# A change to a kernel

A Trainium2 kernel in raw Bass. Each change is traced through the code before it is run; then its result is given, and at the end why.

## The inputs

From the reference program:

~~~python
D_MODEL = 1024
BATCH = 1
SEQ = 512
DEPTH = 2
DEC_BATCH = 8
DEC_SEQ = 1
PAST_LEN = 256
PAGE_SIZE = 128
D_PLE = 256
N_AB_LAYERS = (DEPTH + 1) // 2
N_C_LAYERS = DEPTH // 2
H_A = 8
HD_A = 64
D_A = H_A * HD_A
D_B = D_MODEL - D_A
CONV_B = 3
D_RNN = D_MODEL
N_BLK_C = 8
BS_C = D_RNN // N_BLK_C
CONV_C = 4
LRU_C = 8.0
D_FF = 2816
Q_BLOCK = 128
N_NORMS = 7
EPS = 1e-6
NEG = -1e30
D_IN_AB = 3 * D_A + H_A + 3 * D_B
AB_SPLITS = (D_A, 2 * D_A, 3 * D_A, 3 * D_A + H_A, 3 * D_A + H_A + D_B, 3 * D_A + H_A + 2 * D_B)
kernel_name = 'fox_conv_rglru_hybrid_step'
~~~

The reference program's inputs, by name, type and shape:

~~~text
x_prompt: float32 [1, 512, 1024]
x_sample: float32 [8, 1, 1024]
p_prompt: float32 [2, 1, 512, 256]
p_sample: float32 [2, 8, 1, 256]
cache_k: float32 [20, 1, 128, 8, 64]
cache_v: float32 [20, 1, 128, 8, 64]
cache_logf: float32 [20, 1, 128, 8]
state_conv_b: float32 [8, 1, 2, 512]
state_conv_c: float32 [8, 1, 3, 1024]
state_h_c: float32 [8, 1, 1024]
page_table: int32 [8, 2]
norms: float32 [2, 7, 1024]
ffn1_wi: float32 [2, 1024, 5632]
ffn1_wo: float32 [2, 2816, 1024]
ffn2_wi: float32 [2, 1024, 5632]
ffn2_wo: float32 [2, 2816, 1024]
ple_w_pe: float32 [2, 256, 1024]
ple_w_pg: float32 [2, 1024, 1024]
ab_w_in: float32 [1, 1024, 3080]
ab_b_f: float32 [1, 8]
ab_conv_w: float32 [1, 3, 512]
ab_w_out: float32 [1, 1024, 1024]
c_w_in: float32 [1, 1024, 2048]
c_conv_w: float32 [1, 4, 1024]
c_conv_b: float32 [1, 1024]
c_w_rg: float32 [1, 8, 128, 128]
c_b_rg: float32 [1, 1024]
c_w_ig: float32 [1, 8, 128, 128]
c_b_ig: float32 [1, 1024]
c_lam: float32 [1, 1024]
c_w_out: float32 [1, 1024, 1024]
~~~

## The kernel

This version passes the check below. Parts that the changes do not touch are left out, as marked.

~~~python
import math
from contextlib import ExitStack
import numpy as np
import concourse.bass as bass
from concourse import mybir
F32 = mybir.dt.float32
F32R = mybir.dt.float32r
I32 = mybir.dt.int32
ALU = mybir.AluOpType
ACT = mybir.ActivationFunctionType
AXX = mybir.AxisListType.X
P = 128
D = 1024
KC = D // P
SEQ, DEC = 512, 8
TOK = SEQ + DEC
# ... lines 17 to 20 left out
HID = (14, FT - 14)
HEADS, HD = 8, 64
AC = HEADS * HD // P
D_A = HEADS * HD
# ... lines 25 to 27 left out
PAGES, PAGE = 2, 128
PAST = PAGES * PAGE
BH = DEC * HEADS
# ... lines 31 to 37 left out
RING = 4
STEPS = DEC * PAGES // RING
PARAMS = {}
_at = 0
for _name, _n in (("norm", DEPTH * NN * KC), ("bf", 1), ("convb_w", CB * AC), ("convc_w", CC * KC),
                  ("convc_b", KC), ("b_rg", KC), ("b_ig", KC), ("lam", KC),
                  ("state_b", AC * (CB - 1) * DEC), ("state_c", KC * (CC - 1) * DEC), ("h0", KC * DEC)):
# ... lines 45 to 54 stand in the diff
C_TILES = [("xr", 4), ("gates", 0), ("xr", 5), ("gates", 1), ("xr", 6), ("gates", 2), ("xr", 7), ("gates", 3),
           ("gt", 2), ("gates", 4), ("gt", 3), ("gates", 5), ("gt", 4), ("gates", 6), ("gt", 5), ("gates", 7),
           ("gt", 6), ("gt", 7)]
LAST_PAIRS = ("out23", "out45", "out67")
SUBS = 4 * DEPTH
# ... lines 60 to 84 left out
def make_plan():
# ... lines 86 to 144 left out
    def ab(s):
        w = ("ab_w_in", 0, 0, KC)
        f0 = 3 * D_A
        gate0, c0, x0 = (f0 + HEADS + n * D_A for n in range(3))
# ... lines 149 to 213 left out
PLAN = make_plan()
# ... lines 215 to 221 left out
def trunk(nc, weights, params_d, const_d, x_d, p_d, kpages_d, vpages_d, lfpages_d, table_d,
          y_o, k_o, v_o, logf_o, cx_o, cbstate_o, xr_o, ccstate_o, h_o):
    J, U = PLAN.job, PLAN.unit
# ... lines 225 to 229 left out
    with ctx:
        def sb(name, shape, dt=F32):
            return ctx.enter_context(nc.sbuf_tensor(name, shape, dt))
        def sem(name):
            return ctx.enter_context(nc.semaphore(name))
        def overlay(*groups):
            made, most = [], 0
            for group in groups:
                with ExitStack() as own:
                    made += [own.enter_context(nc.sbuf_tensor(n, s, dt)) for n, s, dt in group]
                    most = max(most, sum(4 * math.prod(s[1:]) for _, s, _ in group))
            sb("under_" + groups[0][0][0], [P, (most + 63) // 4])
            return made
        x = sb("x", [P, KC, TOK])
        act_hi = sb("act_hi", [P, KC, TOK], F32R)
        act_lo = sb("act_lo", [P, KC, TOK], F32R)
        w_hi = [sb(f"w_hi{i}", [P, UNIT], F32R) for i in range(SLOTS)]
        w_raw, w_lo = zip(*(overlay([(f"raw{i}", [P, UNIT], F32)], [(f"w_lo{i}", [P, UNIT], F32R)])
# ... lines 248 to 250 left out
        const = sb("const", [P, N_CONST])
        mean_of = sb("mean_of", [P, P])
        one = sb("one", [P, 1])
# ... lines 254 to 264 left out
        xr_tail = sb("xr_tail", [P, KC, CC - 1 + DEC])
        h_tail = sb("h_tail", [P, KC, 1 + DEC])
        y, ring, v_tok, xi = overlay(
            [("y", [P, KC, TOK], F32)],
            [("ring", [P, RING, D_A], F32), ("v_tok", [P, QB, D_A], F32)],
            [("xi", [P, KC, TOK], F32)])
# ... lines 271 to 277 stand in the diff
            [("p_raw", [P, PLE_K, TOK], F32), ("p_hi", [P, PLE_K, TOK], F32R), ("p_lo", [P, PLE_K, TOK], F32R),
             ("sig", [P, KC, TOK], F32)],
            [("q", [P, AC, TOK], F32), ("k", [P, AC, TOK], F32), ("v", [P, AC, TOK], F32),
             ("conv", [P, AC, TOK], F32), ("sc", [P, QB, SEQ], F32), ("pt", [P, QB, SEQ], F32),
# ... lines 282 to 291 stand in the diff
        gs, us = [m[:, 0, :] for m in gu], [m[:, 1, :] for m in gu]
# ... lines 293 to 301 stand in the diff
            return params[0:parts, at:at + n]
        def gain(s, which, c, scaled=False):
            src = half_norm if scaled else params
            at = ((s // 4) * NN + which) * KC + c
            return src[:, at:at + 1]
# ... lines 307 to 324 left out
        def acc_of(name):
            return acc[PLAN.acc[J[name]]]
# ... lines 327 to 341 left out
        quarter_loaded = [[sem(f"quarter_loaded{n}_{i}") for i in range(3)] + [raw_loaded[n]] for n in range(2)]
# ... lines 343 to 347 left out
        lf_loaded = sem("lf_loaded")
        hi_ready, lo_ready = sem("hi_ready"), sem("lo_ready")
        acc_ready = sem("acc_ready")
# ... lines 351 to 353 left out
        table_set = sem("table_set")
# ... lines 355 to 370 left out
        qbd_zero, qbd_ready, kqbd_ready = sem("qbd_zero"), sem("qbd_ready"), sem("kqbd_ready")
        dscores_ready, dexp_ready, dprobs_ready = sem("dscores_ready"), sem("dexp_ready"), sem("dprobs_ready")
# ... lines 373 to 379 left out
        dve_order, act_order = sem("dve_order"), sem("act_order")
# ... lines 381 to 385 left out
        def wait_job(eng, name_or_j):
            j = J[name_or_j] if isinstance(name_or_j, str) else name_or_j
            eng.wait_ge(acc_ready, j + 1)
        def wait_drained(eng, name):
            eng.wait_ge(drained[PLAN.acc[J[name]]], PLAN.turn[J[name]] + 1)
        def drains(ins, name):
            ins.then_inc(drained[PLAN.acc[J[name]]], 1)
# ... lines 393 to 410 left out
        def _(sp):
# ... lines 412 to 423 left out
            for n in range(2, n_units):
                at, size = PLAN.units[n][1:3]
                if n >= SLOTS:
                    sp.wait_ge(acc_ready, last_job[n - SLOTS] + 1)
# ... lines 428 to 434 left out
        def _(pool):
            pool.memset(mean_of[:, :], 1.0 / D).then_inc(consts_made, 1)
            pool.memset(one[:, :], 1.0).then_inc(consts_made, 1)
            pool.memset(eps[:, :], EPS).then_inc(consts_made, 1)
            pool.wait_ge(in_x[KC - 1], 16)
            pool.dma_start(const[:, :], const_d).then_inc(in_const, 16)
            pool.dma_start(table[:, :], table_d).then_inc(in_table, 16)
            def store(out, src):
                pool.dma_start(out, src).then_inc(stored, 16)
                count[0] += 16
            count = [0]
            for s in range(SUBS):
                if s % 4 == 3:
                    wait_job(pool, f"{s - 1}.out67.1")
# ... lines 449 to 455 stand in the diff
                        at = step % STEPS * RING
                        pages = [pool.value_load(table[0:1, n:n + 1], min_val=0, max_val=kpages_d.shape[0] - 1)
                                 for n in range(at, at + RING)]
                        if step:
                            before = step - 2 if step > STEPS else step - 1
                            wait_job(pool, f"{s}.dec_{'so'[before // STEPS]}{before % STEPS}")
                        for i, page in enumerate(pages):
                            pool.dma_start(ring[:, i, :], src[bass.ds(page, 1), :, :]
                                           .rearrange("a p n -> (a p) n")).then_inc(ring_loaded, 16)
                    def gather_spare(step):
# ... lines 466 to 468 left out
                        if step > STEPS + 1:
                            wait_job(pool, f"{s}.dec_o{step - STEPS - 2}")
                        for i, page in enumerate(pages):
                            whole = vpages_d[bass.ds(page, 1), :, :].rearrange("a p n -> (a p) n")
                            if i < RING - 1:
                                pool.dma_start((xsum, ysum, rs_post)[i][:, 0:D_A], whole).then_inc(spare_loaded, 16)
                            else:
# ... lines 476 to 487 stand in the diff
                        pool.dma_start(ckb[:, h % 2, :], ch_rows[h:h + 1, :].broadcast_to([P, SEQ]))\
                            .then_inc(row_loaded[h % 2], 16)
                    def swap_halves(c):
                        qc, kc = swapped(c)
                        for r in range(2):
                            src, dst = slice(HD * r, HD * (r + 1)), slice(HD * (1 - r), HD * (2 - r))
                            pool.dma_start(kc[dst, 0:SEQ], k[src, c, 0:SEQ]).then_inc(swapped_loaded[c], 16)
                            pool.dma_start(qc[dst, 0:SEQ], q[src, c, 0:SEQ]).then_inc(swapped_loaded[c], 16)
# ... lines 496 to 545 left out
        def _(act):
            order = [0]
            def chained(ins):
                order[0] += 1
                ins.then_inc(act_order, 1)
                act.wait_ge(act_order, order[0])
# ... lines 552 to 568 left out
            def statistics(name, rs):
                wait_job(act, name)
                drains(nc.scalar.activation(two(rs[:, :]), tile_of(J[name]), ACT.Sqrt, bias=eps[:, 0:1]), name)
# ... lines 572 to 599 left out
            def root(name, rs, half):
                wait_job(act, name)
                drains(nc.scalar.activation(cols(rs, half), acc_of(name)[:, 0, 0:HALF], ACT.Sqrt, bias=eps[:, 0:1]), name)
# ... lines 603 to 700 left out
            def attention(s):
# ... lines 702 to 712 left out
                def token_rows(kb):
                    name = f"{s}.vt{kb}"
                    wait_job(act, name)
                    drains(nc.scalar.activation(v_tok[:, kb:kb + 2, :], acc_of(name)[:, :, :], ACT.Copy), name)
# ... lines 717 to 725 left out
                for h in range(HEADS):
                    if h == 2:
                        act.wait_ge(dscores_ready, 1)
                        nc.scalar.activation(ds[:, :], ds[:, :], ACT.Exp, bias=dnmx[:, 0:1],
                                             accum_out=dden[:, 0:1]).then_inc(dexp_ready, 1)
                    for kb in (0, 2):
# ... lines 732 to 737 left out
                        drains(nc.scalar.activation(pt[:, kb + 1, (kb + 1) * P:SEQ], a[:, 1, (kb + 1) * P:SEQ], ACT.Copy),
# ... lines 739 to 753 left out
                    drains(nc.scalar.activation(out[:, P:3 * P], a[HD:P, 0, P:3 * P], ACT.Copy), name)
# ... lines 755 to 764 left out
            def recurrent(s):
# ... lines 766 to 772 left out
                def gates(c):
# ... lines 774 to 779 left out
                    drains(nc.scalar.activation(two(tr[:, :]), tile_of(J[name]), ACT.Tanh, scale=0.5,
# ... lines 781 to 786 left out
                    drains(nc.scalar.activation(two(ti[:, :]), tile_of(J[name]), ACT.Tanh, scale=0.5,
# ... lines 788 to 858 left out
                nc.scalar.activation(h_tail[:, :, :], xi[:, :, SEQ - 1:TOK], ACT.Copy).then_inc(h_kept, 1)
# ... lines 860 to 884 left out
        def _(dve):
            order = [0]
            def chained(ins):
                order[0] += 1
                ins.then_inc(dve_order, 1)
                dve.wait_ge(dve_order, order[0])
            def done(name):
                if name in REFILL:
# ... lines 893 to 895 left out
                    if n == HALVED:
                        at = size // 2
                        dve.wait_ge(half_hi, 1)
                        nc.vector.tensor_tensor(w_lo[n % SLOTS][:, 0:at], raw(n, at),
                                                w_hi[n % SLOTS][:, 0:at].bitcast(F32), ALU.subtract).then_inc(half_lo, 1)
                    dve.wait_ge(hi_ready, n + 1)
                    nc.vector.tensor_tensor(w_lo[n % SLOTS][:, at:size], raw(n, size)[:, at:size],
                                            w_hi[n % SLOTS][:, at:size].bitcast(F32), ALU.subtract).then_inc(lo_ready, 1)
# ... lines 904 to 916 left out
            def split_quarter(n, i):
# ... lines 918 to 922 left out
                nc.vector.tensor_tensor(w_lo[n][:, part], raw(n)[:, part], w_hi[n][:, part].bitcast(F32),
                                        ALU.subtract).then_inc(quarter_lo if i < 3 else lo_ready, 1)
# ... lines 925 to 936 left out
            def low(s, c):
                dve.wait_ge(acth_ready, act_count(s, 0, c))
                nc.vector.scalar_tensor_tensor(out=act_lo[:, c, :], in0=x[:, c, :], scalar=pre_gain(s, c),
                                               in1=act_hi[:, c, :].bitcast(F32), op0=ALU.mult,
                                               op1=ALU.subtract).then_inc(actl_ready, 1)
# ... lines 942 to 974 left out
            def add_whole(s, c):
# ... lines 976 to 978 left out
                nc.vector.tensor_tensor(xsum[:, :], xsum[:, :], xsq[c % 2][:, :], ALU.add).then_inc(xsum_added, 1)
            def embed(s, m):
# ... lines 981 to 983 left out
                drains(nc.vector.tensor_tensor(two(sig[:, m, :]), tile_of(J[name]), two(sig[:, m, :]), ALU.mult), name)
            def embedded(s, m):
                wait_drained(dve, f"{s}.pe{m}")
                nc.vector.tensor_tensor(x[:, m, :], x[:, m, :], sig[:, m, :], ALU.add).then_inc(ple_x, 1)
# ... lines 988 to 1002 left out
            def low_half(s, half, c):
                dve.wait_ge(acth_ready, act_count(s, half, c))
                nc.vector.scalar_tensor_tensor(out=cols(act_lo[:, c, :], half), in0=cols(x[:, c, :], half),
                                               scalar=pre_gain(s, c), in1=cols(act_hi[:, c, :], half).bitcast(F32),
                                               op0=ALU.mult, op1=ALU.subtract).then_inc(actl_ready, 1)
            def add_two(s, half, n):
# ... lines 1009 to 1011 left out
                nc.vector.tensor_tensor(xsum[:, :], xsum[:, :], pair_square(n)[:, :], ALU.add).then_inc(xsum_added, 1)
            def fold_sum(s, half):
                dve.wait_ge(xsum_added, added_count(s, 4 * half + 3))
                nc.vector.tensor_tensor(cols(xsum, 0), cols(xsum, 0), cols(xsum, 1), ALU.add).then_inc(xsum_added, 1)
            def first_drain(s, u, half):
                name = f"{s}.first{u}.{half}"
                wait_job(dve, name)
                src, rs = tile_of(J[name]), both(rs_pre, half)
                if s == S_AB and u < 2:
                    drains(nc.vector.scalar_tensor_tensor(out=half_of(q[:, 2 * u:2 * u + 2, :], half), in0=src,
# ... lines 1022 to 1031 left out
                drains(nc.vector.tensor_tensor(half_of(out, half), src, rs, ALU.mult), name)
            def conv_gates(s, c):
# ... lines 1034 to 1042 left out
                for j in range(CC - 1):
                    back = CC - 1 - j
                    ins = nc.vector.scalar_tensor_tensor(out=out[:, back:SEQ], in0=u[:, 0:SEQ - back],
# ... lines 1046 to 1050 left out
            def begin(s):
# ... lines 1052 to 1103 left out
                if s % 4 == 3:
                    dve.wait_ge(ph_ready, s // 4 + 1)
                    nc.vector.tensor_tensor(p_lo[:, :, :], p_raw[:, :, :], p_hi[:, :, :].bitcast(F32),
                                            ALU.subtract).then_inc(pl_ready, 1)
# ... lines 1108 to 1115 left out
            def scaled(out, name):
                wait_job(dve, name)
                drains(nc.vector.tensor_tensor(two(out), tile_of(J[name]), two(rs_pre[:, :]), ALU.mult), name)
            def hidden(s, j):
# ... lines 1120 to 1122 left out
                row = j if j < HID[0] else j - HID[0]
# ... lines 1124 to 1140 left out
            def out_pair(s, pair):
# ... lines 1142 to 1145 left out
                drains(nc.vector.tensor_tensor(out, tile_of(J[name]), out, ALU.add) if IS_FFN(s) else
                       nc.vector.tensor_copy(out, tile_of(J[name])), name)
            def add_square(s):
                dve.wait_ge(ysq_ready, KC * POSTS.index(s + 1) + 2)
                nc.vector.tensor_tensor(ysum[:, :], ysum[:, :], ysq[1], ALU.add).then_inc(ysum_added, 1)
# ... lines 1151 to 1158 left out
            def outputs(s):
                for m in range(2):
# ... lines 1161 to 1163 left out
                    drains(nc.vector.tensor_tensor(out, tile_of(J[name]), out, ALU.add) if IS_FFN(s) else
# ... lines 1165 to 1179 left out
            def ffn(s):
# ... lines 1181 to 1189 left out
                for m in range(KC):
                    name = f"{s}.part{m}"
                    wait_job(dve, name)
                    drains(nc.vector.tensor_copy(two(y[:, m, :]), tile_of(J[name])), name)
                    done(name)
                for j in range(HID[0], FT):
                    hidden(s, j)
                outputs(s)
            def attention(s):
# ... lines 1199 to 1209 stand in the diff
                wait_job(dve, name)
                drains(nc.vector.tensor_tensor(two(z), acc_of(name)[0:HEADS, :, 0:HALF], two(rs_pre[0:HEADS, :]),
                                               ALU.mult), name)
                wait_drained(dve, name)
                nc.vector.tensor_scalar(z, z, par("bf", 0, 1, HEADS), None, ALU.add).then_inc(f_z, 1)
                done(name)
                dve.wait_ge(f_exp, 1)
                dve.wait_ge(f_z, 1)
                def last_keys():
# ... lines 1219 to 1238 stand in the diff
                                               op1=ALU.add).then_inc(f_log, 1)
                dve.wait_ge(f_log, 1)
                chained(nc.vector.memset(t[1][0:HEADS, :], 1.0))
                nc.vector.tensor_tensor_scan(ch[:, :], t[1][0:HEADS, 0:SEQ], logf[:, 0:SEQ], 0.0,
                                             ALU.mult, ALU.add).then_inc(f_ch, 1)
# ... lines 1244 to 1250 left out
                drains(nc.vector.tensor_copy(cq[:, :, :], acc_of(name)[:, 0, 0:QB * HEADS]
                                             .rearrange("p (a h) -> p a h", a=QB)), name)
                wait_drained(dve, name)
                def softmax(h):
                    for qb in range(QB):
# ... lines 1256 to 1263 left out
                        ins = nc.vector.scalar_tensor_tensor(
                            out=sc[:, qb, 0:w], in0=acc_of(name)[:, qb % 2, 0:w], scalar=cq[:, qb, h:h + 1],
                            in1=ckb[:, h % 2, 0:w], op0=ALU.add, op1=ALU.subtract)
                        if qb % 2:
                            drains(ins, name)
# ... lines 1269 to 1280 left out
                def short_conv(m):
# ... lines 1282 to 1284 left out
                    for tile in "cx":
                        wait_drained(dve, f"{s}.{tile}{m}")
                    chained(nc.vector.tensor_tensor(u[:, :], u[:, :], t[1][:, :], ALU.mult))
                    nc.vector.tensor_copy(cx_tail[:, m, :], u[:, SEQ - CB + 1:TOK]).then_inc(cx_ready, 1)
                    chained(nc.vector.tensor_scalar(out, u[:, :], w(CB - 1), None, ALU.mult))
                    for j in range(CB - 1):
                        back = CB - 1 - j
                        chained(nc.vector.scalar_tensor_tensor(out=out[:, SEQ:TOK], in0=st(j), scalar=w(j),
                                                               in1=out[:, SEQ:TOK], op0=ALU.mult, op1=ALU.add))
                        chained(nc.vector.scalar_tensor_tensor(out=out[:, back:SEQ], in0=u[:, 0:SEQ - back],
                                                               scalar=w(j), in1=out[:, back:SEQ],
                                                               op0=ALU.mult, op1=ALU.add))
# ... lines 1297 to 1316 stand in the diff
                    chained(nc.vector.reciprocal(dden[:, :], dden[:, :]))
                    chained(nc.vector.tensor_scalar(ds[:, :], ds[:, :], dden[:, 0:1], None, ALU.mult))
                    nc.vector.tensor_scalar(dsn[:, :], same_b, ds[:, PAST:PAST + 1], None, ALU.mult)\
                        .then_inc(dprobs_ready, 1)
                def decode_probs():
# ... lines 1322 to 1328 stand in the diff
                    wait_drained(dve, name)
                def decode_out(i):
                    name = f"{s}.dec_o{i}"
                    wait_job(dve, name)
                    n = DEC // STEPS
                    a = acc_of(name)[:, 0, 0:n * AC * 2].rearrange("p (b c r) -> p c b r", b=n, c=AC)
                    for r in range(2):
                        rows = slice(HD * r, HD * (r + 1))
                        ins = nc.vector.tensor_tensor(q[rows, :, SEQ + n * i:SEQ + n * (i + 1)], a[rows, :, :, r],
# ... lines 1338 to 1340 left out
                    drains(ins, name)
# ... lines 1342 to 1381 left out
            def recurrent(s):
                def conv_lo(c):
                    dve.wait_ge(xch_ready, c + 1)
                    nc.vector.tensor_tensor(xc_lo[:, c % 4, :], xi[:, c, :], xc_hi[:, c % 4, :].bitcast(F32),
                                            ALU.subtract).then_inc(xcl_ready, 1)
                def gates(c):
# ... lines 1388 to 1390 left out
                    nc.vector.scalar_tensor_tensor(out=lru_v[:, c, :], in0=a2[:, :], scalar=1.0, in1=th[:, :],
                                                   op0=ALU.add, op1=ALU.mult).then_inc(v_ready, 1)
                    wait_drained(dve, f"{s}.i{c}")
                    nc.vector.scalar_tensor_tensor(out=xi[:, c, :], in0=ti[:, :], scalar=1.0, in1=xi[:, c, :],
                                                   op0=ALU.add, op1=ALU.mult).then_inc(xi_ready, 1)
                def last_drain(out, kind, c):
                    scaled(out[:, c, :], f"{s}.{kind}{c}")
                def scan(c):
# ... lines 1399 to 1402 left out
                    nc.vector.tensor_tensor_scan(xi[:, c, 0:SEQ], lru_a[:, c, 0:SEQ], lru_v[:, c, 0:SEQ], 0.0,
                                                 ALU.mult, ALU.add).then_inc(hs_ready, 1)
# ... lines 1405 to 1509 left out
        def _(pe):
            def claim(j):
                if PLAN.turn[j]:
                    pe.wait_ge(drained[PLAN.acc[j]], PLAN.turn[j])
                return acc[PLAN.acc[j]]
# ... lines 1515 to 1524 left out
            def tile(name, n, ks, at, inp, wait=None, width=P, after=None):
                j = J[name]
                a = claim(j)
                for c in range(ks):
                    if wait is not None:
                        wait(c)
                    ins = chunk(a, n % SLOTS, at(c), *inp(c), c == 0, c == ks - 1, width)
                    if after is not None:
                        after(c)
                ins.then_inc(acc_ready, 1)
# ... lines 1535 to 1541 left out
            def k_outer(jobs, units, inp, wait_hi, wait_lo, chunks=range(KC), before_last=lambda: None):
# ... lines 1543 to 1558 left out
                for c in chunks:
# ... lines 1560 to 1570 left out
                    for n in tiles:
                        ins = product(n, c, w_hi, lo, False, c == chunks[-1])
                        if c == chunks[-1]:
                            ins.then_inc(acc_ready, 1)
            def mean_half(name, parts):
# ... lines 1576 to 1579 left out
                ins.then_inc(acc_ready, 1)
# ... lines 1581 to 1587 left out
            def half_pair(name, unit, half, inp, wait_hi=None, wait_lo=None, before=None):
# ... lines 1589 to 1607 left out
                ins.then_inc(acc_ready, 1)
# ... lines 1609 to 1629 left out
            def begin_whole(s):
                n = U[f"{s}.in0"]
                def pre():
# ... lines 1633 to 1637 left out
                    ins.then_inc(acc_ready, 1)
# ... lines 1639 to 1667 left out
            def mixer_out(s, n0, chunks, order, inp=act_in):
# ... lines 1669 to 1671 left out
                def halves(i, w, part, start, stop):
                    c = chunks[i]
                    for m in range(2):
# ... lines 1675 to 1677 left out
                        if stop:
                            ins.then_inc(acc_ready, 1)
                def third(i, w, part, start, stop):
# ... lines 1681 to 1684 left out
                    if stop:
                        ins.then_inc(acc_ready, 1)
# ... lines 1687 to 1700 left out
            def attention(s):
                begin(s, "q0")
                n = U[f"{s}.f"]
                wait_unit(n)
                tile(f"{s}.f", n, KC, lambda c: c * HEADS, act_in, width=HEADS)
                pair(s, ["k2", "k3"], "k2")
                def column_tile(name, unit, second, after=None):
# ... lines 1708 to 1729 stand in the diff
                        claim(J[f"{s}.dec_o{i}"])
                        wait_drained(pe, f"{s}.dec_p")
                        if i % 2:
                            pe.wait_ge(spare_loaded, 16 * (RING + 1) * (i // 2 + 1))
                        else:
                            pe.wait_ge(ring_loaded, 16 * RING * (STEPS + i // 2 + 1))
                    a = acc_of(f"{s}.dec_o{i}")
                    r = part // 2 * PAGES
                    b = (i * RING + r) // PAGES
# ... lines 1739 to 1751 stand in the diff
                column_tile("v1", "v0", 1, with_keys(0))
                column_tile("v2", "v2", 0)
                column_tile("v3", "v2", 1)
                def token_rows(kb):
                    a = claim(J[f"{s}.vt{kb}"])
# ... lines 1757 to 1762 left out
                    ins.then_inc(acc_ready, 1)
                def decay_column():
# ... lines 1765 to 1769 left out
                    ins.then_inc(acc_ready, 1)
                def scores(h):
                    r, c = h % 2, h // 2
                    own = slice(HD * r, HD * (r + 1)), q[:, c, :], k[:, c, :]
                    other = slice(HD * (1 - r), HD * (2 - r)), *swapped(c)
                    pe.wait_ge(swapped_loaded[c], 64)
                    for qb in range(QB):
                        if qb % 2 == 0:
                            a = claim(J[f"{s}.s{h}.{qb}"])
                        rows, queries, keys = other if qb % 2 else own
                        ins = nc.tensor.matmul(a[:, qb % 2, 0:(qb + 1) * P], queries[rows, qb * P:(qb + 1) * P],
# ... lines 1781 to 1801 stand in the diff
                    ins.then_inc(acc_ready, 1)
                def transposes(h):
                    pe.wait_ge(probs_ready, QB * (h + 1))
                    for kb in range(QB):
                        if kb % 2 == 0:
                            a = claim(J[f"{s}.pt{h}.{kb}"])
# ... lines 1808 to 1810 left out
                        if kb % 2:
                            ins.then_inc(acc_ready, 1)
# ... lines 1813 to 1820 left out
                for h in range(HEADS):
                    if h < AC:
                        column_tile(f"c{h}", f"cx{h}", 0, with_keys(h + 1) if h < 3 else
                                    lambda c: decode_probs() if c == 4 else None)
# ... lines 1825 to 1832 stand in the diff
                    if h < MIX_HEAD:
                        transposes(h)
                    if h + 1 < HEADS:
                        scores(h + 1)
                    a = claim(J[f"{s}.pv{h}"])
                    wait_drained(pe, f"{s}.pt{h}.0")
                    if h == 0:
                        wait_drained(pe, f"{s}.vt0")
                        wait_drained(pe, f"{s}.vt2")
# ... lines 1842 to 1852 left out
                    ins.then_inc(acc_ready, 1)
                mixer_out(s, 0, [*range(AC, KC), *range(AC)], [("halves", i) for i in range(KC)] + [("third", i) for i in range(KC)])
            def recurrent(s):
                begin(s, "xr0")
                for kind, c in C_TILES:
                    n = U[f"{s}.{'ri' if kind == 'gates' else kind}{c // 2 * 2}"]
                    wait_unit(n)
                    if kind == "gates":
                        pe.wait_ge(xcl_ready, c + 1)
                        for i, gate in enumerate("ri"):
                            a = claim(J[f"{s}.{gate}{c}"])
                            chunk(a, n % SLOTS, (2 * (c % 2) + i) * P, xc_hi[:, c % 4, :], xc_lo[:, c % 4, :], True, True)\
                                .then_inc(acc_ready, 1)
# ... lines 1866 to 1886 left out
def kernel(**inputs):
# ... lines 1888 to 1893 left out
    def by_chunk(m):
# ... lines 1895 to 1899 left out
    for _, at, size, (array, layer, k0, ks, ranges) in PLAN.units:
# ... lines 1901 to 1903 left out
    blocks = {
# ... lines 1905 to 1908 left out
        "b_ig": by_chunk(a["c_b_ig"][0]), "lam": by_chunk(a["c_lam"][0]),
        "state_b": by_chunk(a["state_conv_b"][:, 0]).transpose(0, 3, 2, 1),
        "state_c": by_chunk(a["state_conv_c"][:, 0]).transpose(0, 3, 2, 1),
        "h0": by_chunk(a["state_h_c"][:, 0]).transpose(0, 2, 1),
    }
    params = np.concatenate([blocks[n].reshape(P, -1) for n in PARAMS], axis=1)
# ... lines 1915 to 1923 stand in the diff
    k_pages = a["cache_k"][:, 0].reshape(pages, PAGE, AC, P).transpose(0, 3, 2, 1).reshape(pages, P, D_A)
    v_pages = a["cache_v"][:, 0].reshape(pages, PAGE, D_A)
    lf_pages = a["cache_logf"][:, 0].transpose(0, 2, 1)
    host = {"weights": stream, "params": params, "const": const, "x": feature_major(tokens), "p": p,
            "k_pages": k_pages, "v_pages": v_pages, "lf_pages": lf_pages,
            "table": a["page_table"].reshape(1, DEC * PAGES)}
# ... lines 1930 to 1946 left out
    logf, cx, xr, h = o["logf"].T, tokens_of(o["cx"]), tokens_of(o["xr"]), tokens_of(o["h"])
# ... lines 1948 to 1958 left out
~~~

## The check

Each version is built for the chip and then run in the instruction-level simulator with its race detector on. The run must end, and the outputs must be finite and agree with the reference within bounds. A version can fail by a data race, a semaphore race, a deadlock, NaN or inf, wrong values, a read of memory that it has not written, or a refusal by the build. The simulator fills memory that was never written with NaN and refuses most reads of bytes that still belong to an earlier tile.

## Change 1, to the kernel above

~~~diff
--- before.py
+++ after.py
@@ -45,10 +45,11 @@
     PARAMS[_name] = (_at, _n)
     _at += _n
 N_PARAMS = _at
-IDENT, MASK, SAME_B, TO_BH, TO_ROWS = 0, P, 2 * P, 2 * P + DEC, 2 * P + DEC + BH
+ROWS = P // AC
+IDENT, MASK, SAME_B, TO_BH, TO_ROWS = 0, P, 2 * P, 2 * P + DEC, 3 * P + DEC
 N_CONST = TO_ROWS + AC * P
 def head_jobs(h):
-    return [["dec_s1", "c0", "vt0", "vt2", "x0"], ["dec_s2", "c1", "x1"], ["dec_s3", "c2", "dec_t", "x2"], ["dec_p", "c3", "dec_o0", "x3"],
+    return [["dec_s1", "c0", "vt0", "vt2", "x0"], ["dec_s2", "c1", "x1"], ["dec_s3", "c2", "x2"], ["dec_p", "c3", "dec_o0", "x3"],
             ["dec_o1", "b0"], ["dec_o2", "b1"], ["dec_o3", "b2"], ["pt7.0", "pt7.2", "b3"]][h]
 B_TILES = {4: [0], 5: [1], 6: [2], 7: [3]}
 MIX_HEAD = 7
@@ -271,7 +272,7 @@
         (hid_hi, hid_lo, gu0, gu1,
          p_raw, p_hi, p_lo, sig,
          q, k, v, conv, sc, pt, ckb, logf, ch, cq, nmx, den, rden, cx_tail,
-         qbd, kqbd, sT, dlf, dch, ds, dsn, pT, onew, dnmx, dden, dtmp,
+         qz, kq, sums, snew, dlf, dch, ds, dsn, pT, onew, dnmx, dden, dtmp,
          lru_a, lru_v, gt, xc_hi, xc_lo) = overlay(
             [("hid_hi", [P, HID[0], TOK], F32R), ("hid_lo", [P, HID[0], TOK], F32R),
              ("gu0", [P, 2, TOK], F32), ("gu1", [P, 2, TOK], F32)],
@@ -282,10 +283,10 @@
              ("ckb", [P, 2, SEQ], F32), ("logf", [HEADS, TOK], F32), ("ch", [HEADS, SEQ], F32),
              ("cq", [P, QB, HEADS], F32), ("nmx", [P, QB], F32), ("den", [P, QB], F32), ("rden", [P, QB], F32),
              ("cx_tail", [P, AC, CB - 1 + DEC], F32),
-             ("qbd", [P, DEC, AC, 2], F32), ("kqbd", [P, DEC, AC, 2], F32), ("sT", [P, PAGES * BH], F32),
-             ("dlf", [BH, PAST + 1], F32), ("dch", [BH, PAST + 1], F32), ("ds", [BH, PAST + 1], F32),
-             ("dsn", [BH, DEC], F32), ("pT", [P, PAGES * BH], F32), ("onew", [P, AC, DEC], F32),
-             ("dnmx", [BH, 1], F32), ("dden", [BH, 1], F32), ("dtmp", [BH, DEC], F32)],
+             ("qz", [P, DEC * (P + 2)], F32), ("kq", [P, P], F32), ("sums", [P, PAST], F32), ("snew", [P, 1], F32),
+             ("dlf", [P, PAST + 1], F32), ("dch", [P, PAST + 1], F32), ("ds", [P, PAST + 1], F32),
+             ("dsn", [P, DEC], F32), ("pT", [P, PAGES * P], F32), ("onew", [P, AC, DEC], F32),
+             ("dnmx", [P, 1], F32), ("dden", [P, 1], F32), ("dtmp", [P, DEC], F32)],
             [("lru_a", [P, KC, TOK], F32), ("lru_v", [P, KC, TOK], F32), ("gt", [P, KC, TOK], F32),
              ("xc_hi", [P, 4, TOK], F32R), ("xc_lo", [P, 4, TOK], F32R)])
         gu = [gu0, gu1, ysq_both]
@@ -293,9 +294,9 @@
         table = sb("table", [1, DEC * PAGES], I32)
         ident = const[:, IDENT:IDENT + P]
         mask = const[:, MASK:MASK + P]
-        same_b = const[0:BH, SAME_B:SAME_B + DEC]
-        to_bh = const[0:HEADS, TO_BH:TO_BH + BH]
-        to_rows = const[0:BH, TO_ROWS:TO_ROWS + AC * P]
+        same_b = const[:, SAME_B:SAME_B + DEC]
+        to_bh = const[0:HEADS, TO_BH:TO_BH + P]
+        to_rows = const[:, TO_ROWS:TO_ROWS + AC * P]
         acc = [ctx.enter_context(nc.psum_tensor(f"acc{i}", [P, 2, 512], F32)) for i in range(ACCS)]
         def par(name, i=0, n=1, parts=P):
             at = PARAMS[name][0] + i
@@ -449,7 +450,9 @@
                     pool.dma_start(p_raw[:, :, :], p_d[s // 4]).then_inc(p_loaded, 16)
                 if s == S_AB:
                     pool.wait_ge(x_ready, x_count(s, 1, KC - 1))
-                    nc.gpsimd.memset(qbd[:, :, :, :], 0.0).then_inc(qbd_zero, 1)
+                    nc.gpsimd.memset(qz[:, :], 0.0).then_inc(qbd_zero, 1)
+                    nc.gpsimd.memset(kq[:, :], 0.0).then_inc(qbd_zero, 1)
+                    nc.gpsimd.memset(dlf[:, :], 0.0).then_inc(qbd_zero, 1)
                     pool.wait_ge(in_table, 16)
                     def gather(step):
                         src = kpages_d if step < STEPS else vpages_d
@@ -476,12 +479,15 @@
                                 pool.dma_start(sc[:, 0, P:SEQ], whole[:, 0:D_A - P]).then_inc(spare_loaded, 16)
                                 pool.dma_start(sc[:, 1, 2 * P:3 * P], whole[:, D_A - P:D_A]).then_inc(spare_loaded, 16)
                     gather(0)
+                    pool.wait_ge(qbd_zero, 3)
                     for n in range(DEC * PAGES):
                         page = pool.value_load(table[0:1, n:n + 1], min_val=0, max_val=kpages_d.shape[0] - 1)
                         b, g = divmod(n, PAGES)
-                        pool.dma_start(dlf[b * HEADS:(b + 1) * HEADS, g * PAGE:(g + 1) * PAGE],
-                                       lfpages_d[bass.ds(page, 1), :, :].rearrange("a h n -> (a h) n"))\
-                            .then_inc(lf_loaded, 16)
+                        rates = lfpages_d[bass.ds(page, 1), :, :].rearrange("a h n -> (a h) n")
+                        for c in range(AC):
+                            row = ROWS * c + 2 * b
+                            pool.dma_start(dlf[row:row + 2, g * PAGE:(g + 1) * PAGE], rates[2 * c:2 * c + 2, :])\
+                                .then_inc(lf_loaded, 16)
                     def decay_row(h):
                         if h >= 2:
                             pool.wait_ge(scores_ready, QB * (h - 1))
@@ -1199,11 +1205,16 @@
                 def key_scores(i):
                     name = f"{s}.dec_s{i}"
                     wait_job(dve, name)
-                    pick = lambda z: z.rearrange("p (g n) -> p g n", g=PAGES)[:, :, i * BH // STEPS:(i + 1) * BH // STEPS]
-                    ins = nc.vector.tensor_copy(pick(sT[:, :]), pick(acc_of(name)[:, 0, 0:PAGES * BH]))
+                    a = acc_of(name)
+                    if i == 0:
+                        ins = nc.vector.tensor_copy(sums[:, :], a[:, 0, 0:PAST])
+                    else:
+                        wait_drained(dve, f"{s}.dec_s{i - 1}")
+                        ins = nc.vector.tensor_tensor(sums[:, :], a[:, 0, 0:PAST], sums[:, :], ALU.add)
                     if i == STEPS - 1:
                         chained(ins)
-                        ins = nc.vector.tensor_tensor(dtmp[:, :], acc_of(name)[0:BH, 1, 0:DEC], same_b, ALU.mult)
+                        chained(nc.vector.tensor_copy(snew[:, :], a[:, 1, DEC:DEC + 1]))
+                        ins = nc.vector.tensor_tensor(dtmp[:, :], a[:, 1, 0:DEC], same_b, ALU.mult)
                     drains(ins, name)
                 name = f"{s}.f"
                 z, mag, e = t[0][0:HEADS, :], xsq[0][0:HEADS, :], xsq[1][0:HEADS, :]
@@ -1219,20 +1230,22 @@
                     for m in (2, 3):
                         scaled(k[:, m, :], f"{s}.k{m}")
                         done(f"{s}.k{m}")
-                    dve.wait_ge(qbd_zero, 1)
+                    dve.wait_ge(qbd_zero, 3)
                     for m in range(AC + 2):
                         wait_first(dve, s, m)
                     for m in (2, 3):
                         wait_drained(dve, f"{s}.k{m}")
+                    by_request = qz[:, :].rearrange("p (b n) -> p b n", n=P + 2)[:, :, 0:P]\
+                        .rearrange("p b (c n) -> p b c n", c=AC)
+                    by_chunk = kq[:, :].rearrange("p (c b r) -> p c b r", c=AC, r=2)
                     for r in range(2):
                         rows = slice(HD * r, HD * (r + 1))
-                        nc.vector.tensor_copy(qbd[rows, :, :, r], q[rows, :, SEQ:TOK].rearrange("p c b -> p b c"))\
+                        nc.vector.tensor_copy(by_request[rows, :, :, r], q[rows, :, SEQ:TOK].rearrange("p c b -> p b c"))\
                             .then_inc(qbd_ready, 1)
-                    dve.wait_ge(qbd_ready, 2)
-                    knew = k[:, :, SEQ:TOK].rearrange("p c b -> p b c")
                     for r in range(2):
-                        nc.vector.tensor_tensor(kqbd[:, :, :, r], qbd[:, :, :, r], knew, ALU.mult)\
-                            .then_inc(kqbd_ready, 1)
+                        rows = slice(HD * r, HD * (r + 1))
+                        nc.vector.tensor_tensor(by_chunk[rows, :, 0:DEC, r], q[rows, :, SEQ:TOK], k[rows, :, SEQ:TOK],
+                                                ALU.mult).then_inc(kqbd_ready, 1)
                 log1p(e, HEADS, (mag, t[1][0:HEADS, :]), last_keys)
                 chained(nc.vector.tensor_scalar(mag, z, 0.0, None, ALU.min))
                 nc.vector.scalar_tensor_tensor(out=logf[:, :], in0=e, scalar=-2.0, in1=mag, op0=ALU.mult,
@@ -1297,20 +1310,15 @@
                 def decay_sums():
                     wait_drained(dve, f"{s}.dec_s3")
                     chained(nc.vector.reduce_sum(dlf[:, PAST:PAST + 1], dtmp[:, :], AXX))
-                    dve.wait_ge(lf_loaded, 16 * DEC * PAGES)
+                    dve.wait_ge(lf_loaded, 16 * DEC * PAGES * AC)
                     chained(nc.vector.memset(ds[:, :], 1.0))
                     chained(nc.vector.tensor_tensor_scan(dch[:, :], ds[:, :], dlf[:, :], 0.0, ALU.mult, ALU.add))
                 def decode_softmax():
-                    name = f"{s}.dec_t"
-                    wait_job(dve, name)
-                    a = acc_of(name)
                     last = dch[:, PAST:PAST + 1]
-                    chained(nc.vector.scalar_tensor_tensor(out=ds[:, 0:PAST], in0=a[0:BH, 0, 0:PAST], scalar=last,
+                    chained(nc.vector.scalar_tensor_tensor(out=ds[:, 0:PAST], in0=sums[:, :], scalar=last,
                                                            in1=dch[:, 0:PAST], op0=ALU.add, op1=ALU.subtract))
-                    drains(nc.vector.scalar_tensor_tensor(out=ds[:, PAST:PAST + 1], in0=a[0:BH, 1, 0:1],
-                                                          scalar=last, in1=last, op0=ALU.add, op1=ALU.subtract),
-                           name)
-                    wait_drained(dve, name)
+                    chained(nc.vector.scalar_tensor_tensor(out=ds[:, PAST:PAST + 1], in0=snew[:, :],
+                                                           scalar=last, in1=last, op0=ALU.add, op1=ALU.subtract))
                     nc.vector.tensor_reduce(dnmx[:, :], ds[:, :], AXX, ALU.max, negate=True)\
                         .then_inc(dscores_ready, 1)
                     dve.wait_ge(dexp_ready, 1)
@@ -1322,7 +1330,7 @@
                     name = f"{s}.dec_p"
                     wait_job(dve, name)
                     a = acc_of(name)
-                    chained(nc.vector.tensor_copy(pT[:, :], a[:, 0, 0:PAGES * BH]))
+                    chained(nc.vector.tensor_copy(pT[:, :], a[:, 0, 0:PAGES * P]))
                     drains(nc.vector.tensor_tensor(onew[:, :, :], a[:, 1, 0:AC * DEC]
                                                    .rearrange("p (c b) -> p c b", c=AC),
                                                    v[:, :, SEQ:TOK], ALU.mult), name)
@@ -1708,22 +1716,25 @@
                     n = U[f"{s}.{unit}"]
                     wait_unit(n)
                     tile(f"{s}.{name}", n, KC, lambda c: (2 * c + second) * P, act_in, after=after)
-                def key_scores(i, r):
-                    if i == 0 and r == 0:
+                def key_scores(i, n):
+                    if i == 0 and n == 0:
                         pe.wait_ge(in_const, 16)
                         pe.wait_ge(qbd_ready, 2)
-                    if r == 0:
+                    if n == 0:
                         claim(J[f"{s}.dec_s{i}"])
                         pe.wait_ge(ring_loaded, 16 * RING * (i + 1))
                     a = acc_of(f"{s}.dec_s{i}")
-                    b, g = divmod(i * RING + r, PAGES)
+                    b = i * RING // PAGES + n
                     for c in range(AC):
-                        at = g * BH + b * HEADS + 2 * c
-                        ins = nc.tensor.matmul(a[:, 0, at:at + 2], ring[:, r, c * P:(c + 1) * P],
-                                               qbd[:, b, c, :], start=True, stop=True)
-                    if r == RING - 1:
+                        ins = nc.tensor.matmul(a[c * ROWS:(c + 1) * ROWS, 0, 0:PAST],
+                                               qz[:, b * P + c * ROWS:b * P + (c + 1) * ROWS],
+                                               ring[:, n * PAGES:(n + 1) * PAGES, c * P:(c + 1) * P],
+                                               start=n == 0, stop=n == RING // PAGES - 1)
+                    if n == RING // PAGES - 1:
                         if i == STEPS - 1:
-                            ins = nc.tensor.matmul(a[0:BH, 1, 0:DEC], to_bh, logf[:, SEQ:TOK], start=True, stop=True)
+                            nc.tensor.matmul(a[:, 1, 0:DEC], to_bh, logf[:, SEQ:TOK], start=True, stop=True)
+                            pe.wait_ge(kqbd_ready, 2)
+                            ins = nc.tensor.matmul(a[:, 1, DEC:DEC + 1], kq[:, :], one[:, :], start=True, stop=True)
                         ins.then_inc(acc_ready, 1)
                 def decode_out(i, part):
                     if part == 0:
@@ -1739,13 +1750,13 @@
                     for c in range(part % 2 * 2, part % 2 * 2 + 2):
                         at = (r // PAGES * AC + c) * 2
                         for g in range(PAGES):
-                            src = g * BH + b * HEADS + 2 * c
+                            src = g * P + c * ROWS + 2 * b
                             ins = nc.tensor.matmul(a[:, 0, at:at + 2], value_page(i, r + g, c),
                                                    pT[:, src:src + 2], start=g == 0, stop=g == PAGES - 1)
                     if part == 3:
                         ins.then_inc(acc_ready, 1)
                 def with_keys(i):
-                    return lambda c: key_scores(i, c - 3) if 3 <= c < 7 else None
+                    return lambda c: key_scores(i, (c - 3) // 2) if c in (3, 5) else None
                 def with_values(i):
                     return lambda c: decode_out(i, c - 3) if 3 <= c < 7 else None
                 column_tile("v0", "v0", 0)
@@ -1781,21 +1792,11 @@
                                                keys[rows, 0:(qb + 1) * P], start=True, stop=True)
                         if qb % 2:
                             ins.then_inc(acc_ready, 1)
-                def decode_scores():
-                    a = claim(J[f"{s}.dec_t"])
-                    for i in range(STEPS):
-                        wait_drained(pe, f"{s}.dec_s{i}")
-                    for g in range(PAGES):
-                        nc.tensor.transpose(a[0:BH, 0, g * PAGE:(g + 1) * PAGE], sT[:, g * BH:(g + 1) * BH], ident)
-                    pe.wait_ge(kqbd_ready, 2)
-                    nc.tensor.matmul(a[0:BH, 1, 0:1], kqbd[:, :, :, :].rearrange("p b c r -> p (b c r)"), one[:, :],
-                                     start=True, stop=True).then_inc(acc_ready, 1)
                 def decode_probs():
                     a = claim(J[f"{s}.dec_p"])
                     pe.wait_ge(dprobs_ready, 1)
                     for g in range(PAGES):
-                        nc.tensor.transpose(a[:, 0, g * BH:(g + 1) * BH], ds[:, g * PAGE:(g + 1) * PAGE],
-                                            const[0:BH, IDENT:IDENT + BH])
+                        nc.tensor.transpose(a[:, 0, g * P:(g + 1) * P], ds[:, g * PAGE:(g + 1) * PAGE], ident)
                     for c in range(AC):
                         ins = nc.tensor.matmul(a[:, 1, c * DEC:(c + 1) * DEC], to_rows[:, c * P:(c + 1) * P],
                                                dsn[:, :], start=True, stop=True)
@@ -1825,8 +1826,7 @@
                         if h == 0:
                             token_rows(0)
                             token_rows(2)
-                        column_tile(f"x{h}", f"cx{h}", 1, with_values(0) if h == 3 else
-                                    (lambda c: decode_scores() if c == 2 else None) if h == 2 else None)
+                        column_tile(f"x{h}", f"cx{h}", 1, with_values(0) if h == 3 else None)
                     for m in B_TILES.get(h, []):
                         column_tile(f"b{m}", f"b{m // 2 * 2}", m % 2, with_values(h - 3) if h < MIX_HEAD else
                                     lambda c: transposes(MIX_HEAD) if c == 6 else None)
@@ -1915,9 +1915,12 @@
     const = np.zeros((P, N_CONST), f32)
     const[:, IDENT:IDENT + P] = np.eye(P)
     const[:, MASK:MASK + P] = np.triu(np.full((P, P), NEG), 1)
-    const[0:BH, SAME_B:SAME_B + DEC] = np.repeat(np.eye(DEC), HEADS, axis=0)
-    const[0:HEADS, TO_BH:TO_BH + BH] = np.tile(np.eye(HEADS), (1, DEC))
-    const[0:BH, TO_ROWS:TO_ROWS + AC * P] = np.tile(np.repeat(np.eye(HEADS), HD, axis=1), (DEC, 1))
+    for head in range(HEADS):
+        for b in range(DEC):
+            row = ROWS * (head // 2) + 2 * b + head % 2
+            const[row, SAME_B + b] = 1.0
+            const[head, TO_BH + row] = 1.0
+            const[row, TO_ROWS + head * HD:TO_ROWS + (head + 1) * HD] = 1.0
     tokens = np.concatenate([a["x_prompt"][0], a["x_sample"][:, 0]])
     p = np.stack([feature_major(np.concatenate([a["p_prompt"][i, 0], a["p_sample"][i, :, 0]])) for i in range(DEPTH)])
     pages = a["cache_k"].shape[0]
~~~

### Trace

1. The hunks in order.
- Constants: `ROWS = P // AC` = 32. TO_BH grows from 64 to 128 columns, so TO_ROWS = 3·128+8 = 392 and N_CONST = 904. Job `dec_t` leaves head 2.
- Overlay: `qbd`, `kqbd`, `sT` become `qz` [128,1040], `kq` [128,128], `sums` [128,256], `snew` [128,1]. The `d*` tiles grow from 64 to 128 partitions and `pT` to 256 columns.
- Const views: 128 rows for `same_b`, `to_rows`; 128 columns for `to_bh`.
- Pool: three memsets on `qbd_zero`; 64 DMAs into `dlf` on `lf_loaded`.
- Vector: `key_scores` sums in SBUF; `last_keys` fills `qz`, `kq`; `decay_sums` waits 16·16·4 = 1024; `decode_softmax` reads SBUF; `pT` copy is wider.
- Tensor: `key_scores` has K pages as moving operand, with four outputs at partitions 32c; `decode_out` index; `with_keys` at c = 3 and 5; `decode_scores` removed; `decode_probs` transposes 128 rows.
- Host: `const` filled by row = 32·(head//2)+2b+head%2.

2. Query layout. The write view has stride 130 per request, so (b,c,r) lands at 130b+32c+r. The read is `qz[:, b * P + c * ROWS:...]`, starting at 128b+32c, so the element is local column 2b+r. b=0 gives 0 and 1, b=3 gives 6 and 7, b=7 gives 14 and 15, all below 32. The largest index is 910+96+1 = 1007, inside block 7 (896 to 1023). Does an entry of one request leak into another's block? Every entry is at 128b+32c+2b+r, so none does. Shapes are [64,8,4] on both sides of the copy.

3. Score matmul. lhsT is [128,32] and rhs is `ring[:, 2n:2n+2, 128c:128c+128]`, [128,2,128] = 256 columns against an output of 256 fp32, 1 KiB in one bank. The host's page layout puts feature on partition and (chunk, token) on the free axis, so the contraction is right. STEPS = 8·2/4 = 4 and b = 2i+n: step 0 takes requests 0 and 1, step 2 takes 4 and 5, step 3 takes 6 and 7. Page r = 2n+g lands at columns 128g, in token order.

4. PSUM flags. At n=0 four `start` matmuls hit the four quadrants of one bank; at n=1 each accumulates. Does the start for c=1 clear the bits of c=0? The Trainium skill's PSUM page gives the clear as bank × written quadrants, and each M=32 output at 32c is exactly one quadrant. The four open groups are independent. The output starts 0/32/64/96 are legal column tiles by the TensorE page. The column tile between c=3 and c=5 writes its own claimed accumulator. Rows of other requests get 0 from zero weights and finite keys.

5. Vector sum. i=0 copies all 128 partitions, each written by one of the four quadrant groups. i=1..3 add after `wait_drained(dve, f"{s}.dec_s{i - 1}")`, so the same-engine read after write is covered. At i=3 the add is `chained`, `snew` is `chained`, and `dtmp` drains; `decay_sums` waits for `dec_s3`. Each instruction has only one PSUM tensor input.

6. Last step's bank 1. `to_bh` [8,128] with `logf` [8,8] gives [128,8]; then `kq` with `one` gives column 8. The second `start` clears bits, not data, and the first result needs no further accumulation. Each destination is read only after `acc_ready`, which the last matmul increments; matmuls complete in program order. `kq` index is 32c+2b+r (the group is 4·16·2), matching the row rule. `kqbd_ready` comes from `last_keys`, the same Vector code that gives `qbd_ready`, already required by step 0, so no new wait cycle arises.

7. Zeroes. `qz`, `kq` and `dlf` memsets give `qbd_zero` 3. Vector waits 3 before both fills, and PE gets its order through `qbd_ready` 2 and `kqbd_ready` 2. Could a `dlf` DMA pass the Pool memset? `pool.wait_ge(qbd_zero, 3)` stands before the DMA loop. Column 256 is rewritten by Vector after its own wait of 3, and the DMAs touch columns 0 to 255 only.

8. `lf_loaded`: 16 pages × 4 chunks × 16 = 1024, equal to the wait. Page n=0 writes rows 0-1, 32-33, 64-65, 96-97; n=15 writes 14-15 through 110-111 at columns 128 to 255. `rates[2c:2c+2]` supplies heads 2c, 2c+1. Unused rows stay 0 from the memset.

9. Softmax. On an unused row sums = 0, dch = 0, last = 0 (`to_bh` is zero there), so ds = 0, exp = 1, dden = 257: finite. `same_b` is zero there, so `dsn` is 0. Both ds writes are `chained` before the reduce. The visible ACT exp uses `ds[:, :]`, `dnmx`, `dden`, which all have 128 rows now.

10. Probabilities. Two 128×128 transposes fill columns 0 to 255 of bank 0; `pT` copies 256. `decode_out` reads g·128+32c+2b, width 2: for b=7, c=3, g=1 that is 238 and 239, within 256. `to_rows` maps row to head·64..+64, so chunk c gives features of heads 2c, 2c+1. Garbage rows are never selected.

11. Removed block. `decode_scores` held waits for `dec_s0..3` drained and `kqbd_ready`. `sT` is gone, PE no longer reads the sums, and the `kqbd_ready` wait moved. Accumulator reuse still goes through `claim`. `acc_ready` order: `dec_s1` ends at c=5 of `c0`, before `c0` ends, as the list says. The allocation of accumulators is not printed, so the shift of turns cannot be followed further.

12. Overlay bytes. The attention group reaches 58,224 before `qz`. `qz` ends at 62,384, `kq` at 62,896, `sums` at 63,920, the three 1,028-byte tiles near 67,008, and the end is near 68,270 against 66,560 for the other groups. Growth is about 1.7 KB plus 256 B in `const`. The full total needs UNIT and SLOTS, which are not printed. Does the `qz`/`kq` memset hit live `gu0`/`gu1` bytes of the earlier sublayer? Pool first waits `x_ready` for the last chunk of this sublayer's input, which follows that sublayer's outputs and so its hidden tiles.

13. Weighing. No fault was found on the printed lines. The riskiest access is the four-quadrant accumulation across n=0 and n=1 in one bank; `start=n == 0` with outputs at `c * ROWS` closes it by quadrant. What remains is the builder's view of partition-96 outputs and the small space growth. The forecast is a pass.

Verdict before the run: it passes the check (chance of passing: 80 in 100).

### Result

The version failed with a data race.

~~~text
RaceCondition: Single-core race (core 0)
WRITE(dnmx) without proper synchronization with prior op READ(table) which is Pool_sequencer instruction #342, but this WRITE is only synchronized with Pool_sequencer instructions through #291.
Prior Instruction I-1303 :  PL TensorLoad out=[R[Pool_tmp_load_table_1302]] in=[dt.int32@table_set+8:[[16, 1], [1, 1]]] 
Current Instruction I-3977 : DVE TensorReduce wait:S[dve_order]>=59 out=[dt.float32@dnmx_set:[[1, 128], [1, 1]]] in=[dt.float32@ds_set:[[257, 128], [1, 257]]] op=AluOpType.max axis=AxisListType.X negate=True  update:S[dscores_ready]++1
~~~

## Trying a fix

`dnmx` and `table` share bytes. `overlay` closes its groups, then reserves `most` plus up to 63 bytes, but `most` omits padding between tensors. The message's `table_set+8` fits likely 32-byte starts. The attention sizes sum to 68,232, so `under_hid_hi` takes 68,292, padded to 68,320, where `table` starts. Padding of 48 (`nmx`, `den`, `rden`), 28 (`snew`) and 84 (`dlf`, `dch`, `ds`) moves `dnmx` from 68,192 to 68,352: 32 bytes, eight elements, into `table`. Formerly 66,560-byte groups hid this; the enlarged attention group, chiefly the `qz` line, now sets `most`. Vector's write is ordered only through Pool #291, the table load is #342. More waits would leave the two tensors sharing bytes. The reservation must count each tensor's padding; mending `overlay` covers `dden`, `dtmp` and its other callers.

~~~diff
--- before.py
+++ after.py
@@ -239,5 +239,5 @@
                 with ExitStack() as own:
                     made += [own.enter_context(nc.sbuf_tensor(n, s, dt)) for n, s, dt in group]
-                    most = max(most, sum(4 * math.prod(s[1:]) for _, s, _ in group))
+                    most = max(most, sum((4 * math.prod(s[1:]) + 31) // 32 * 32 for _, s, _ in group))
             sb("under_" + groups[0][0][0], [P, (most + 63) // 4])
             return made
~~~

With padding counted, the attention group needs 68,448 bytes, its `dtmp` ends there, and the reservation of 68,508 bytes puts `table` at 68,512. No overlay member reaches it. The reservation grows by 192 padded bytes; other overlays grow little or not at all. The space total is not printed, so running out of SBUF is a small risk. A fault in the later exponent, transposes or value products could still have been hidden, but their counts and shapes agree. Chance of passing: 88 in 100.

The patched version passed the check.

The run confirms that counting each tensor's padding in `most` removes the overlap of `dnmx` and `table` and that this check finds no other fault behind it; the patched version was not run on a chip. The patch cures the fault without adding order and keeps the whole change. It gives up 192 padded bytes of SBUF. The 32-byte start is inferred from the message, not proven.

## Why change 1 failed

The rule is that a hand-made overlay must reserve the padded extent of its largest group, because the next `sb` starts where the reservation ends. It comes from the code of `overlay` and from the element offset that the detector names. Before the change the attention group summed to 63,044 bytes under a maximum of 66,560, so its padding fell in spare space.

A chip would be at risk too: nothing orders the two accesses, so Pool could load `dnmx` bits as a page number (not run). By the same arithmetic `onew` likely overlaps elements 0 to 7.

The trace in hindsight. Step 12 stood at the fault. It put the group's end "near 68,270", where the raw sum is 68,232, and asked only about total capacity and live `gu0`/`gu1` bytes. It took for granted that `overlay` reserves what its tensors occupy. The slack in `[P, (most + 63) // 4]` is at most 63 bytes for the whole group, although the group has several tensors whose sizes are not multiples of 32.

Placing the group's tail beside the next `sb` would have shown the overlap.

Step 13 then dismissed the matter as "small space growth". The four-quadrant accumulation that it ranked riskiest is not named by the message, and the patched version passed with it unchanged.

To carry over. When a change alters the tensors of a hand-made overlay, add up each group with each tensor padded to the allocator's granularity and compare the furthest end with the bytes reserved, not only with SBUF capacity. Then check which tensor is allocated next.
